# A change to a kernel

A Trainium2 kernel in Tile. Each change is traced through the code before it is run; then its result is given, and at the end why.

## The inputs

From the reference program:

~~~python
D_MODEL = 2048
BATCH = 1
SEQ = 256
DEPTH = 2
GRID_W = 64
CTX_LEN = 256
N_MIXERS = 3
EXPAND = 2
D_BRANCH = EXPAND * D_MODEL
FNET_GROUPS = 16
FNET_GROUP_DIM = D_BRANCH // FNET_GROUPS
ATTN_HEAD_DIM = 64
ATTN_Q_HEADS = D_BRANCH // ATTN_HEAD_DIM
ATTN_KV_HEADS = 8
ATTN_GROUP = ATTN_Q_HEADS // ATTN_KV_HEADS
WINDOW = 128
ATTN_BLOCK = 128
ROPE_BASE = 10000.0
GMLP_CHUNK = 128
GMLP_GROUPS = 16
GMLP_GROUP_DIM = D_BRANCH // GMLP_GROUPS
EPS = 1e-6
NEG_INF = -1e30
kernel_name = 'hybrid_fnet_swa_gmlp_prefix_dit'
_drawn_inputs = setup_inputs
def setup_inputs(seed: int = 0) -> dict:
    key = jax.random.key(seed)
    ks = jax.random.split(key, 18)
    n_of = [len(range(m, DEPTH, N_MIXERS)) for m in range(N_MIXERS)]
    kvw2 = 2 * ATTN_KV_HEADS * ATTN_HEAD_DIM
    def nrm(k, shape, s):
        return jax.random.normal(k, shape, jnp.float32) * s
    return {
        'x': nrm(ks[0], (BATCH, SEQ, D_MODEL), 1.0),
        'c': nrm(ks[1], (BATCH, D_MODEL), 1.0),
        'ctx': nrm(ks[2], (BATCH, CTX_LEN, D_MODEL), 1.0),
        'c_ctx': nrm(ks[3], (D_MODEL,), 1.0),
        'norm_g': 1.0 + nrm(ks[4], (DEPTH, D_MODEL), 0.02),
        'ada_w': nrm(ks[5], (DEPTH, D_MODEL, 3 * D_MODEL), 0.5 * D_MODEL ** -0.5),
        'ada_b': nrm(ks[6], (DEPTH, 3 * D_MODEL), 0.02),
        'w_out': nrm(ks[7], (DEPTH, D_BRANCH, D_MODEL), D_BRANCH ** -0.5),
        'fnet_w_in': nrm(ks[8], (n_of[0], D_MODEL, 2 * D_BRANCH), D_MODEL ** -0.5),
        'fnet_w_mix': nrm(ks[9], (n_of[0], FNET_GROUPS, FNET_GROUP_DIM, FNET_GROUP_DIM), FNET_GROUP_DIM ** -0.5),
        'attn_w_in': nrm(ks[10], (n_of[1], D_MODEL, 2 * D_BRANCH + kvw2), D_MODEL ** -0.5),
        'attn_sink': nrm(ks[11], (n_of[1], ATTN_Q_HEADS), 0.5),
        'gmlp_w_in': nrm(ks[12], (n_of[2], D_MODEL, 3 * D_BRANCH), D_MODEL ** -0.5),
        'gmlp_w_s': nrm(ks[13], (n_of[2], GMLP_GROUPS, GMLP_CHUNK, GMLP_CHUNK), GMLP_CHUNK ** -0.5),
        'gmlp_b_s': 1.0 + nrm(ks[14], (n_of[2], GMLP_GROUPS, GMLP_CHUNK), 0.02),
        'gmlp_ln_g': 1.0 + nrm(ks[15], (n_of[2], D_BRANCH), 0.02),
        'gmlp_ln_b': nrm(ks[16], (n_of[2], D_BRANCH), 0.02),
        'final_g': 1.0 + nrm(ks[17], (D_MODEL,), 0.02),
    }
def setup_inputs(seed=0):
    import zlib
    import numpy as np
    out = dict(_drawn_inputs(seed))
    spreads = {}
    factors = {'ctx': 4.084, 'norm_g': 8.0, 'ada_b': 4.499, 'attn_sink': 8.0, 'final_g': 2.823}
    for name, (base, spread) in spreads.items():
        noise = np.random.default_rng([zlib.crc32(name.encode()), seed]).standard_normal(out[name].shape)
        drawn = base * np.exp(spread * noise) if base else spread * noise
        out[name] = __import__('jax').numpy.asarray(drawn.astype(out[name].dtype))
    for name, factor in factors.items():
        out[name] = (out[name] * factor).astype(out[name].dtype)
    return out
~~~

## The kernel

This version passes the check below. Parts that the changes do not touch are left out, as marked.

~~~python
from contextlib import ExitStack, nullcontext
import numpy as np
import concourse.bass as bass
import concourse.tile as tile
from concourse import mybir
from concourse._compat import with_exitstack
from concourse.masks import make_identity
F32 = mybir.dt.float32
F32R = mybir.dt.float32r
AF = mybir.ActivationFunctionType
ALU = mybir.AluOpType
AX = mybir.AxisListType
P = 128
D = 2048
KT = D // P
DB = 4096
NB = DB // P
N = 256
G = 16
GD = 256
NE = 6
EPS = 1e-6
@with_exitstack
def tile_dit(ctx: ExitStack, tc: tile.TileContext, a: dict, out: bass.AP):
    nc = tc.nc
    V, S, PE, GP = nc.vector, nc.scalar, nc.tensor, nc.gpsimd
    const = ctx.enter_context(tc.tile_pool(name="const", bufs=1))
    rawp = ctx.enter_context(tc.tile_pool(name="raw", bufs=3))
    wsp = ctx.enter_context(tc.tile_pool(name="ws", bufs=6))
    actp = ctx.enter_context(tc.tile_pool(name="act", bufs=20))
    pp = ctx.enter_context(tc.tile_pool(name="ps", bufs=8, space=bass.MemoryType.PSUM))
    dram = ctx.enter_context(tc.tile_pool(name="dram", bufs=1, space=bass.MemoryType.DRAM))
    def psum():
        return pp.tile([P, 512], F32, tag="ps", name="ps")
    def raw(src, q=None):
        t = rawp.tile([P, D], F32, tag="raw", name="raw")
        n = src.shape[-1]
        last_dma[0] = (q or nc.sync).dma_start(t[:, :n], src).ins
        return t
    last_dma = [None]
    def act(dt=F32):
        return actp.tile([P, 512], dt, tag="act", name="act")
    def cload(name, shape, q=None, pool=const):
        t = pool.tile(shape, F32, tag=name, name=name)
        (q or nc.gpsimd).dma_start(t, a[name])
        return t
    def split(h, l, src):
        S.copy(h, src)
        V.tensor_tensor(l, src, h.bitcast(F32), op=ALU.subtract)
    def ws(name, dt=F32):
        return wsp.tile([P, 1024], dt, tag="ws", name=name)
    def half_split(t, i):
        h, l = ws("wh", F32R), ws("wl", F32R)
        cast[0] = S.copy(h, t[:, i * 1024 : (i + 1) * 1024]).ins
        V.tensor_tensor(l, t[:, i * 1024 : (i + 1) * 1024], h.bitcast(F32), op=ALU.subtract)
        return h, l
    cast = [None]
    def ws_split(t):
        return [half_split(t, i) for i in range(2)]
    def mm3(o, wh, wl, xh, xl, start, stop):
        PE.matmul(o, wh, xh, start=start, stop=False)
        PE.matmul(o, wh, xl, start=False, stop=False)
        return PE.matmul(o, wl, xh, start=False, stop=stop).ins
    epsd = const.tile([P, 1], F32, name="epsd")
    GP.memset(epsd, EPS)
    def root(r, v, t, src, bias=None, between=lambda: None):
        first = S.activation(t, src, AF.Sqrt, bias=epsd if bias is None else bias, scale=1.0 / D).ins
        vi = V.tensor_scalar(v, src, 1.0 / D, EPS if bias is None else bias, op0=ALU.mult, op1=ALU.add).ins
        with tc.issue_after(vi):
            between()
        V.reciprocal(r, t)
        V.tensor_tensor(t, r, r, op=ALU.mult)
        V.scalar_tensor_tensor(t, t, -0.5, v, op0=ALU.mult, op1=ALU.mult)
        return first, V.scalar_tensor_tensor(r, t, 1.5, r, op0=ALU.add, op1=ALU.mult).ins
    ident = const.tile([P, P], F32, name="ident")
    make_identity(nc, ident)
    ones = const.tile([P, 1], F32, name="ones")
    GP.memset(ones, 1.0)
    mhalf = const.tile([P, 4], F32, name="mhalf")
    GP.memset(mhalf, -0.5)
    def bcast_rows(r4, dst):
        o = psum()
        for t in range(4):
            PE.matmul(o[:, t * P : (t + 1) * P], r4[:, t : t + 1].broadcast_to([P, P]), ident, start=True, stop=True)
        S.copy(dst, o)
    gs0 = const.tile([P, KT, 2], F32, name="gs0")
    sh0 = const.tile([P, KT, 2], F32, name="sh0")
    gt0 = const.tile([P, KT, 2], F32, name="gt0")
    gs1 = const.tile([P, KT, 2], F32, name="gs1")
    sh1 = const.tile([P, KT, 2], F32, name="sh1")
    gt1 = const.tile([P, KT, 1], F32, name="gt1")
# ... lines 92 to 95 left out
    root_set = const.tile([P, 1], F32, name="root_set")
    S.activation(root_set, epsd, AF.Sqrt)
    sel = const.tile([P, 2], F32, name="sel")
    V.tensor_reduce(sel, ident.rearrange("p (c s) -> p s c", s=32)[:, 0:2, :], axis=AX.X, op=ALU.add)
    def load_uh(g, kh, ld=raw):
        v = ld(a["wu"][g, kh])[:, : 8 * 2 * 127].rearrange("p (k s c) -> p k s c", k=8, s=2)
        m = wsp.tile([P, 8, 127], F32, tag="ws", name="wm")
        V.tensor_tensor(m, v[:, :, 0, :], v[:, :, 1, :], op=ALU.subtract)
        V.tensor_tensor(v[:, :, 0, :], v[:, :, 0, :], v[:, :, 1, :], op=ALU.add)
        return v[:, :, 0, :], m
    def wf(name, dt=F32):
        return wfp.tile([P, 1024], dt, tag="wf", name=name)
    def split_uh(v, m, nms=("m", "p")):
        fl = {}
        for nm, t in [(nm, {"m": m, "p": v}[nm]) for nm in nms]:
            l, h = (wf(f"w{nm}{x}", F32R)[:, : 8 * 127].rearrange("p (k c) -> p k c", k=8) for x in "lh")
            split(h, l, t)
            fl[nm] = (h, l)
        return fl
    def raw_u(src):
        ucnt[0] += 1
        if ucnt[0] % 4:
            return raw(src)
        t = rawu.tile([P, D], F32, tag="rawu", name="rawu")
        nc.sync.dma_start(t[:, : src.shape[-1]], src)
        return t
    ucnt = [0]
    def load_u(g):
        return [split_uh(*f) for f in [load_uh(g, kh, raw_u) for kh in range(2)]]
    lay0 = ctx.enter_context(ExitStack())
    adap = lay0.enter_context(tc.tile_pool(name="ada", bufs=1))
    hxp = lay0.enter_context(tc.tile_pool(name="hx", bufs=14))
    c32 = adap.tile([P, KT, 32], F32, name="c32")
# ... lines 129 to 131 left out
    def hxt(dt=F32):
        return hxp.tile([P, 512], dt, tag="hx", name="hx")
    def h_tile(k):
        return hxt(F32R) if k in outer else act(F32R)
    r_bc = adap.tile([P, 512], F32, name="r_bc")
# ... lines 137 to 140 left out
    sx = sta.enter_context(tc.tile_pool(name="sx", reuse_waits="tile", bufs=1))
    zd = [dram.tile([P, 512], F32, name=f"zd{b}") for b in range(NE)]
    wu0 = []
    with tc.tile_pool(name="st", reuse_waits="tile", bufs=1, side="right") as st, ExitStack() as sts:
        dm = sx.tile([P, 2, N], F32, name="dm")
        ss = st.tile([P, 4, 4], F32, name="ss")
        rr = st.tile([P, 4], F32, name="rr")
        f0 = st.tile([P, KT, 2], F32, name="f0")
        sh16 = st.tile([P, KT, 2], F32, name="sh16")
# ... lines 150 to 152 left out
        def raw_st(src):
            n = ring[0] % ring[1]
            ring[0] += 1
            if n < 3:
                t = rawp.tile([P, D], F32, tag="raw", name="raw")
            elif n < 5:
                t = st.tile([P, D], F32, tag="raw2", name="raw2", bufs=2)
            else:
                t = r3[0].tile([P, D], F32, tag="raw3", name="raw3")
            load(t[:, : src.shape[-1]], src)
            return t
        def load(dst, src):
            with tc.issue_after(last_dma[0]) if last_dma[0] else nullcontext():
                last_dma[0] = nc.sync.dma_start(dst, src).ins
        extp = []
        def ext(dt=F32):
            return extp[0].tile([P, 512], dt, tag="ext", name="ext")
# ... lines 170 to 174 left out
        def ada_load(n):
            i, which, kg = strips[n]
            adat[n] = raw_st(a["awp"][which, i, kg])
        for t in range(4):
            xn.append(sx.tile([P, D], F32, tag="xn", name="xn", bufs=4))
# ... lines 180 to 186 left out
        def pinned():
            return tc.issue_after(pe_end[0]) if pe_end[0] else nullcontext()
        def square(t, n=2, b=0):
            w = 2048 // n
            for c, f in enumerate((S, V)):
                dump = wsp.tile([P, 1024], F32, tag="ws", name="dump")[:, 0:w]
                x = xn[t][:, (b + c) * w : (b + c + 1) * w]
                o = ss[:, t, b + c : b + c + 1]
                if f is S:
                    S.activation(dump, x, AF.Square, accum_out=o)
                else:
                    V.tensor_tensor_reduce(dump, x, x, 1.0, 0.0, ALU.mult, ALU.add, o)
        def norm(s, between=lambda: None, under=lambda: None):
            q = slice(2 * s, 2 * s + 2)
            s2 = st.tile([P, 2], F32, name=f"s2{s}")
            with tc.issue_after(rend[0]) if s else nullcontext():
                V.tensor_reduce(s2, ss[:, q, 0 : 2 if s else 4], axis=AX.X, op=ALU.add)
            v, r, t = (st.tile([P, 2], F32, name=f"r{n}{s}") for n in "vrt")
            chain = root(r, v, t, s2, None, between)[1]
            dh = sx.tile([P, 2, N], F32R, name=f"dh{s}")
            dl = sx.tile([P, 2, N], F32R, name=f"dl{s}")
# ... lines 208 to 217 left out
        def xsplit(t, c):
            h, l = (sx.tile([P, 512], F32R, tag=f"xs{j}", name=f"xs{j}", bufs=4) for j in range(2))
            split(h, l, xn[t][:, c * 512 : (c + 1) * 512])
            xs[t, c] = (h, l)
        def dft(s, c):
            xv = [xs.pop((2 * s + tt, c)) for tt in range(2)]
            dh, dl = dd[s]
            for kp in (2 * c, 2 * c + 1):
                o = psum()
                for kk in range(2):
                    for tt in range(2):
                        q = slice((kp % 2) * N + kk * P, (kp % 2) * N + (kk + 1) * P)
                        pe_end[0] = mm3(o[:, kk * N : (kk + 1) * N], xv[tt][0][:, q], xv[tt][1][:, q], dh[:, tt, :], dl[:, tt, :], tt == 0, tt == 1)
                rawx[kp][s] = act()
                S.copy(rawx[kp][s], o)
        xT = [[None, None] for _ in range(8)]
        def turn_x(s, kps):
            o = {kp: psum() for kp in kps}
            for tt in range(2):
                for kp in kps:
                    for kk in range(2):
                        pe_end[0] = PE.transpose(o[kp][:, kk * N + tt * P : kk * N + (tt + 1) * P], xn[2 * s + tt][:, (2 * kp + kk) * P : (2 * kp + kk + 1) * P], ident).ins
            return o
        def copy_x(s, kp, o):
            xT[kp][s] = hxt() if kp < 4 else act()
            if kp % 2:
                S.copy(xT[kp][s], o)
            else:
                V.tensor_copy(xT[kp][s], o)
        def x_load(kp):
            t = xT[kp][1] = hxt()
            load(t.rearrange("p (k n) -> p k n", k=2), a["xT"][:, 2 * kp : 2 * kp + 2, N : 2 * N])
# ... lines 250 to 264 left out
        def rows_of(which):
            r = st.tile([P, 512], F32, tag="rows", name="rows")
            S.copy(r, oa.pop(which))
            return r
        def turn():
# ... lines 270 to 276 left out
            mod = st.tile([P, 4, 2], F32, tag="mod", name="mod")
# ... lines 278 to 284 left out
        def z_load(i):
            if i:
                t = [wf("wr"), wf("wr"), (ws if i == 2 else wf)("wr")]
            else:
                t = [sx.tile([P, D], F32, tag="xn", name="xn", bufs=4) for _ in range(2)]
                t = [t[0][:, 0:1024], t[0][:, 1024:2048], t[1][:, 0:1024]]
            for j in range(2):
                load(t[j], a["wz0"][i, :, j * 1024 : (j + 1) * 1024])
            load(t[2].rearrange("p (b c) -> p b c", b=NE - 4), a["wz"][0 : NE - 4, :, i * 512 : (i + 1) * 512].rearrange("b p c -> p b c"))
            return t
        def z_split(i, t):
            h, l = ((wf if i % 2 else ws)(n, F32R) for n in ("wh", "wl"))
            split(h, l, t)
            return h, l
        def z_w(i, t, half):
            p = z_split(i, t[half])
            if half == 0:
                q = z_split(i, t[2])
                zb[i] = [tuple(x[:, b * 512 : (b + 1) * 512] for x in q) for b in range(NE - 4)]
            for j in (2 * half, 2 * half + 1):
                zw[4 * i + j] = [
                    *(tuple(t[:, (j % 2) * 512 + b * P : (j % 2) * 512 + (b + 1) * P] for t in p) for b in range(4)),
                    *(tuple(t[:, j * P : (j + 1) * P] for t in q) for q in zb[i]),
                ]
# ... lines 309 to 311 left out
        def z_x(k):
            h, l = (ext(F32R), ext(F32R)) if k else (hxt(F32R), hxt(F32R))
            for s in range(2):
                q = slice(s * N, (s + 1) * N)
                t = xT[k // 2][s][:, (k % 2) * N : (k % 2 + 1) * N]
                V.scalar_tensor_tensor(t, t, gs0[:, k, s : s + 1], r_bc[:, q], op0=ALU.mult, op1=ALU.mult)
                S.activation(h[:, q], t, AF.Identity, bias=sh0[:, k, s : s + 1])
                z_l[k] = V.scalar_tensor_tensor(l[:, q], t, sh0[:, k, s : s + 1], h[:, q].bitcast(F32), op0=ALU.add, op1=ALU.subtract).ins
            zx[k] = (h, l)
        def z_step(k, bs=range(NE)):
            if not zo:
                zo.extend(psum() for _ in range(NE))
            with pinned():
                for b in bs:
                    pe_end[0] = mm3(zo[b], *zw[k][b], *zx[k], k == 0, k == KT - 1)
            if NE - 1 in bs:
                zx.pop(k)
# ... lines 329 to 408 left out
        wfp = us.enter_context(tc.tile_pool(name="wfp", reuse_waits="tile", bufs=8))
        extp.append(sts.enter_context(tc.tile_pool(name="extp", reuse_waits="tile", bufs=10, side="right")))
        r3.append(sts.enter_context(tc.tile_pool(name="raw3", reuse_waits="tile", bufs=1, side="right")))
        ub = us.enter_context(tc.tile_pool(name="ub", reuse_waits="tile", bufs=1))
        ch = ub.tile([P, 4, P], F32R, name="ch")
        cl = ub.tile([P, 4, P], F32R, name="cl")
        ring[:] = 0, 6
        for i in range(4):
            for j in range(4):
# ... lines 418 to 436 left out
                if i == 2 and j == 2:
                    cst = wsp.tile([P, 4, P], F32, tag="ws", name="cst")
# ... lines 439 to 450 left out
    uc = us.enter_context(tc.tile_pool(name="uc", reuse_waits="tile", bufs=2, side="right"))
    mk = cload("mk", [96, G], pool=adap)
    wsr = wsp.tile([P, 512], F32, tag="ws", name="wsr")
# ... lines 454 to 459 left out
    ua = us.enter_context(tc.tile_pool(name="ua", reuse_waits="tile", bufs=2))
    def load_m(g):
        m = uc.tile([P, 2, GD], F32, tag="m", name="m", bufs=1) if g else wsp.tile([P, 2, GD], F32, tag="ws", name="m")
        (nc.scalar if g else nc.gpsimd).dma_start(m, a["wm"][g])
        mt = wsp.tile([P, 2, GD], F32, tag="ws", name="mt")
        lr = uc.tile([P, 2, GD], F32R, tag="ml", name="ml")
        mh = uc.tile([P, 2, GD], F32R, tag="mh", name="mh")
# ... lines 467 to 477 left out
        pqh = ua.tile([P, 512], F32R, tag="pqh", name="pqh")
        pql = ua.tile([P, 512], F32R, tag="pql", name="pql")
        split(pqh, pql, o)
        sp = ua.tile([96, GD], F32R, tag="sp", name="sp")
# ... lines 482 to 485 left out
    fd = [dram.tile([P, 512], F32, name=f"fd{b}") for b in range(NB)]
    rawu = us.enter_context(tc.tile_pool(name="rawu", reuse_waits="tile", bufs=1))
    up = us.enter_context(tc.tile_pool(name="up", reuse_waits="tile", bufs=2))
    asp = up.tile([96, 2, 130], F32R, name="asp", bufs=1)
    for g in range(G):
        w = load_u(g) if g else wu0
        if g == 0:
            am = []
            for i in range(2):
                mh = up.tile([P, 2, P], F32R, name=f"mh{i}", bufs=1)
                ml = up.tile([P, 2, P], F32R, name=f"ml{i}", bufs=1)
# ... lines 497 to 502 left out
        oa = {}
        def part(xs, ks=range(KT)):
            for nm, c0, c1 in xs:
                if nm not in oa:
                    oa[nm] = psum()[0:127, 0 : 2 * (c1 - c0)].rearrange("p (s j) -> p s j", s=2)
            for k in ks:
                for nm, c0, c1 in xs:
                    wh, wl = w[k // 8][nm]
                    h, l = hx[k]
                    mm3(oa[nm], wh[:, k % 8, :], wl[:, k % 8, :], h[:, :, c0:c1], l[:, :, c0:c1], k == 0, k == KT - 1)
# ... lines 513 to 517 left out
        if g == 0:
# ... lines 519 to 522 left out
            osl = up.tile([32, 2, 130], F32, name="osl", bufs=1)
            S.copy(osl, o2[32:64])
            osp = up.tile([32, 2, 130], F32, name="osp", bufs=1)
# ... lines 526 to 537 left out
        ph = up.tile([127, 2, 130], F32R, tag="aph", name="aph")
        pl = up.tile([127, 2, 130], F32R, tag="apl", name="apl")
        split(ph, pl, oa["p"])
        def mix(g=g, mh=mh, ml=ml, ph=ph, pl=pl, pqh=pqh, pql=pql, sp=sp):
            for db in range(2):
# ... lines 543 to 551 left out
                gsb = up.tile([P, 2, P], F32, tag="gsb", name="gsb")
                S.copy(gsb, gv)
                ft = up.tile([P, 2, N], F32, tag="ft", name="ft")
# ... lines 555 to 561 left out
    def ada_done(i):
        layer, which, dst = ((0, 2, gt0), (1, 1, gs1), (1, 0, sh1), (1, 2, gt1))[i]
        ns = dst.shape[-1]
        V.tensor_tensor(dst, acc[:, i, 0, :, 0:ns], acc[:, i, 1, :, 0:ns], op=ALU.add)
        V.tensor_tensor(dst, dst, adab[:, layer, which, :, 0:ns], op=ALU.add)
        if (layer, which) == (1, 1):
            V.scalar_tensor_tensor(dst, dst, 1.0, ng[:, 1], op0=ALU.add, op1=ALU.mult)
    def ada_jobs():
        for pieces in ((0,), (1, 2, 3)):
            for kh in range(2):
                cb = adat.tile([P, 2, 1024], F32, tag="cb", name="cb")
# ... lines 573 to 589 left out
    adat = lay0.enter_context(tc.tile_pool(name="adat", bufs=1))
    junk = adat.tile([P, 1024], F32, name="junk")
    acc = adat.tile([P, 4, 2, KT, 2], F32, name="acc")
    with tc.tile_pool(name="yp", reuse_waits="tile", bufs=32) as ypool:
        ys = []
        for b in range(NB):
            y = ypool.tile([P, 512], F32, tag="y", name="y")
# ... lines 597 to 599 left out
        def make_hs(k):
            xt = act()
            hs_end[2] = nc.gpsimd.dma_start(xt, a["xT"][:, k, :]).ins
            h, l = h_tile(k), h_tile(k)
            for s in range(2):
                q = slice(s * N, (s + 1) * N)
                t = xt[:, q]
                V.scalar_tensor_tensor(t, t, gs0[:, k, s : s + 1], r_bc[:, q], op0=ALU.mult, op1=ALU.mult)
                hs_end[1] = S.activation(h[:, q], t, AF.Identity, bias=sh0[:, k, s : s + 1]).ins
                hs_end[0] = V.scalar_tensor_tensor(l[:, q], t, sh0[:, k, s : s + 1], h[:, q].bitcast(F32), op0=ALU.add, op1=ALU.subtract).ins
            hs.append((h, l))
        with tc.tile_pool(name="zp", reuse_waits="tile", bufs=2) as zp:
            def z_out(b, o):
                y = ys[b]
                z = zp.tile([P, 512], F32, tag="z", name="z")
                S.activation(z, o, AF.Silu)
                V.tensor_tensor(y, y, z, op=ALU.mult)
                if b >= NE + 4:
                    with tc.issue_after(hs_end[0]) if b < NE + 8 else nullcontext():
                        for _ in range(2 if b % 4 == 2 else 1):
                            next(ada)
            o4 = [psum() for _ in range(4)]
            for kg in range(4):
                wr = rawp.tile([P, D], F32, tag="raw", name="raw")
# ... lines 624 to 641 left out
            for b in range(NE):
                z = zp.tile([P, 512], F32, tag="z", name="z")
# ... lines 644 to 658 left out
        def y_split0(i):
            for j in range(2):
                h, l = hxt(F32R), hxt(F32R)
                split(h, l, ys[i % 16 * 2 + j])
                yy[i, j] = (h, l)
# ... lines 664 to 686 left out
        for i in range(32):
# ... lines 688 to 700 left out
            if i == 31:
                kv_raw = raw(a["wkv"][0])
                kv_h = wsp.tile([P, 1024], F32R, tag="ws", name="wh")
                kv_l = wsp.tile([P, 1024], F32R, tag="ws", name="wl")
                kv_w.append(S.copy(kv_h, kv_raw[:, 0:1024]).ins)
            if i == 24:
                S.activation(junk[:, 0:1], epsd, AF.Sqrt)
# ... lines 708 to 713 left out
    x1d = dram.tile([2, P, D], F32, name="x1d")
    gated = dram.tile([1, D], F32, name="gated")
    vd = dram.tile([8, 32, 16, P], F32, name="vd")
    def x1_turn(tb, c):
        o = psum()
        for j in range(4):
            p_end[0] = PE.transpose(o[:, j * P : (j + 1) * P], x1[c * 4 + j][:, tb * P : (tb + 1) * P], ident).ins
        turned.append((tb, c, o))
    def x1_out(tb, c, o):
        t = act()
        S.copy(t, o)
        nc.scalar.dma_start(x1d[tb, :, c * 512 : (c + 1) * 512], t)
    p_end, turned = [None], []
    o = psum()
    p_end[0] = PE.transpose(o[0:KT, 0:P], gt1.rearrange("p k s -> p (k s)"), ident).ins
    gr = const.tile([KT, P], F32, name="gr")
    with tc.issue_after(sq_end[0]):
        S.copy(gr, o[0:KT, 0:P])
    nc.gpsimd.dma_start(gated.rearrange("o (k p) -> (o k) p", p=P), gr)
    for c in range(2):
# ... lines 734 to 744 left out
    qr, qv, qt = (const.tile([P, 4], F32, name=f"q{n}") for n in "rvt")
    with tc.issue_after(add_end[0]):
        add_end[0] = V.tensor_tensor(kv_l, kv_raw[:, 0:1024], kv_h.bitcast(F32), op=ALU.subtract).ins
    with tc.issue_after(add_end[0]):
        rooted, q_end = root(qr, qv, qt, o.rearrange("p (t c) -> p t c", c=64)[:, 0:4, 0])
# ... lines 750 to 757 left out
    for s in range(2):
        o = psum()[:, 0:N]
        for t in range(2):
            with tc.issue_after(p_end[0]):
                p_end[0] = PE.matmul(o[:, t * P : (t + 1) * P], qr[:, 2 * s + t : 2 * s + t + 1].broadcast_to([P, P]), ident, start=True, stop=True).ins
        spread = S.copy(r_bc1[:, s * N : (s + 1) * N], o).ins
        rows1.append(o)
    with tc.issue_after(p_end[0]):
# ... lines 766 to 768 left out
    l1c = ctx.enter_context(tc.tile_pool(name="l1c", reuse_waits="tile", bufs=1))
# ... lines 770 to 772 left out
    nsink = l1c.tile([P, 64], F32, name="nsink")
    V.tensor_scalar(nsink, sink, -1.0, None, op0=ALU.mult)
    def roped(dst, src, tb, pool, tag="rt", eng=V):
        t2 = pool.tile([P, 512], F32, tag=tag, name="rt")
        sv = src.rearrange("p (h d) -> p h d", d=64)
        eng.tensor_tensor(dst.rearrange("p (h d) -> p h d", d=64), sv, rope[:, 0, tb, :].unsqueeze(1).broadcast_to([P, 8, 64]), op=ALU.mult)
        s4 = src.rearrange("p (h a t i) -> p h a t i", a=2, t=2, i=16)
        t4 = t2.rearrange("p (h a t i) -> p h a t i", a=2, t=2, i=16)
        sn = rope[:, 1, tb, :].rearrange("p (a t i) -> p a t i", a=2, t=2)
        for t in range(2):
            eng.tensor_tensor(t4[:, :, :, t, :], s4[:, :, :, 1 - t, :], sn[:, :, t, :].unsqueeze(1).broadcast_to([P, 8, 2, 16]), op=ALU.mult)
        eng.tensor_tensor(dst, dst, t2, op=ALU.add)
    with tc.tile_pool(name="h1", reuse_waits="tile", bufs=16) as h1p:
        hx1 = []
        kT = []
        with tc.tile_pool(name="kvp", reuse_waits="tile", bufs=2) as kvp:
            hc1 = []
            for k in range(KT):
                hx = h1p.tile([P, 512], F32R, tag="h1", name="h1")
                hc = kvp.tile([P, 512], F32R, tag="h1c", name="h1c", bufs=16)
                t = kvp.tile([P, 512], F32, tag="ht", name="ht")
                for s, h in ((0, hx), (1, hc)):
                    q = slice(s * N, (s + 1) * N)
                    V.scalar_tensor_tensor(t[:, q], x1[k][:, q], gs1[:, k, s : s + 1], r_bc1[:, q] if k else rows1[s], op0=ALU.mult, op1=ALU.mult)
                    hx_act = S.activation(h[:, 0:N], t[:, q], AF.Identity, bias=sh1[:, k, s : s + 1]).ins
                    hx_end = V.scalar_tensor_tensor(h[:, N : 2 * N], t[:, q], sh1[:, k, s : s + 1], h[:, 0:N].bitcast(F32), op0=ALU.add, op1=ALU.subtract).ins
                if k == 0:
                    hx_first = (hx_end, hx_act)
# ... lines 801 to 821 left out
            for tb in range(4):
                for half in range(2):
                    t = kvp.tile([P, 4, 2, 64], F32R, tag="v", name="v", bufs=3)
                    src = o[tb][1][:, half * 256 : (half + 1) * 256].rearrange("p (h d) -> p h d", d=64)
                    split(t[:, :, 0, :], t[:, :, 1, :], src)
                    for g in range(4):
                        dst = vd[half * 4 : half * 4 + 4, :, tb * 4 + g, :].rearrange("h j c -> j h c")
                        nc.gpsimd.dma_start(dst, t[g * 32 : g * 32 + 32].rearrange("p h s d -> p h (s d)").bitcast(F32))
                t = kvp.tile([P, 512], F32, tag="kr", name="kr", bufs=4)
                if tb < 2:
                    roped(t, o[tb][0], tb, kvp)
                else:
                    S.copy(t, o[tb][0])
                kr.append(t)
            for hp in range(4):
# ... lines 837 to 839 left out
                t = act()
                S.copy(t, o)
                kT.append(t)
        y1 = []
        raw1, fin = [None], []
        oA, curw, kg1, yh = [], [None], [0], []
        with tc.tile_pool(name="at", reuse_waits="tile", bufs=2) as at:
# ... lines 847 to 849 left out
            def w1_next():
                n = kg1[0]
                kg1[0] += 1
                if n % 2 == 0:
                    raw1[0] = raw(a["wo1a"][n // 2])
                return half_split(raw1[0], n % 2)
            def y_split(k):
                if 16 <= k < 20:
                    t = act(F32R)
                else:
                    t = (h1p if k < 16 else fin[0]).tile([P, 512], F32R, tag="h1" if k < 16 else "ys", name="ys", bufs=16)
                split(t[:, 0:N], t[:, N : 2 * N], y1[k // 2][:, (k % 2) * N : (k % 2 + 1) * N])
                yh.append(t)
            def o1_step(k, os_, wh, wl):
                while len(yh) <= min(k + (6 if k < 12 else 2), NB - 1) and (len(yh) < 20 or fin):
                    y_split(len(yh))
                for tb in range(2):
                    mm3(os_[tb], yh[k][:, tb * P : (tb + 1) * P], yh[k][:, N + tb * P : N + (tb + 1) * P], wh, wl, k == 0, k == NB - 1)
            now, posts, turns = [-1], [], {}
            def prep_kk(hk):
                kkh = at.tile([P, 512], F32R, tag="kkh", name="kkh")
                kkl = at.tile([P, 512], F32R, tag="kkl", name="kkl")
                b = (hk % 2) * 64
                src = kT[hk // 2][b : b + 64, :]
                with tc.issue_after(kk_hold[0]) if hk < 2 else nullcontext():
                    for c in (0, 64):
                        S.copy(kkh[c : c + 64, :], src)
                for c in (0, 64):
                    (GP if hk else V).tensor_tensor(kkl[c : c + 64, :], src, kkh[b : b + 64, :].bitcast(F32), op=ALU.subtract)
                kk[hk] = (kkh, kkl)
            def finish_q(hk, oq):
                qr = []
                for tb in range(2):
# ... lines 883 to 885 left out
                    else:
                        t0 = act()
                        S.copy(t0, oq[tb])
                        roped(t, t0, tb, actp, "act", GP)
                    qr.append(t)
                if now[0] < 0:
                    prep_kk(hk)
                    for p2 in range(2):
                        defer.append(lambda p2=p2: q_cast(hk, p2, q_turn(p2, qr)))
                else:
                    posts.append((now[0] + 2, lambda: prep_kk(hk)))
                    for p2 in range(2):
                        turns[now[0] + 3 + p2] = lambda p2=p2: (hk, p2, q_turn(p2, qr))
            def q_turn(p2, qr):
                o = psum()
                for pr in range(2):
                    for tb in range(2):
                        c = (p2 * 2 + pr) * P
                        PE.transpose(o[:, (pr * 2 + tb) * P : (pr * 2 + tb + 1) * P], qr[tb][:, c : c + P], ident)
                return o
            def q_cast(hk, p2, o):
                qa = at.tile([P, 512], F32R, tag="qa", name="qa", bufs=3)
                qb = at.tile([P, 512], F32R, tag="qb", name="qb", bufs=3)
                S.copy(qa[0:64, :], o[0:64, :])
                S.copy(qb[64:128, :], o[64:128, :])
                V.tensor_tensor(qa[64:128, :], o[0:64, :], qa[0:64, :].bitcast(F32), op=ALU.subtract)
                V.tensor_tensor(qb[0:64, :], o[64:128, :], qb[64:128, :].bitcast(F32), op=ALU.subtract)
                qq[hk, p2] = (qa, qb)
            def units():
                order = [("q", 0)]
                for hk in range(8):
                    if hk < 7:
                        order.append(("q", hk + 1))
                    order += [("z", b) for b in range(hk * 4, hk * 4 + 4)]
                for kind, n in order:
                    if kind == "q":
                        oq = []
                        for kg in range(4):
                            for i in range(2):
                                yield kind, n, kg * 2 + i, oq
                    else:
                        oz = []
                        for i in range(2):
                            yield kind, n, i, oz
                for k in range(14):
                    yield "o", k // 2, k % 2, None
            ulist = list(units())
            raws1 = {}
            pos = [0]
            def prep(u):
                kind, n, i, _ = u
                if kind == "o":
                    if i == 1:
                        return None
                    return w1_next()
                src = (kind, n, i // 2)
                if src not in raws1:
                    raws1[src] = raw(a["wq"][n, i // 2] if kind == "q" else a["wz1"][n])
                return half_split(raws1[src], i % 2)
            ready = {}
            def w_cast(n):
                if n >= len(ulist) or n in ready:
                    return
                kind, b, i, _ = ulist[n]
                if kind == "o":
                    if i:
                        ready[n] = ready[n - 1]
                        return
                    if b % 2 == 0:
                        raw1[0] = raw(a["wo1a"][b // 2])
                    t, i = raw1[0], b % 2
                    kg1[0] = b + 1
                else:
                    src = (kind, b, i // 2)
                    if src not in raws1:
                        raws1[src] = raw(a["wq"][b, i // 2] if kind == "q" else a["wz1"][b])
                    t, i = raws1[src], i % 2
                h = ws("wh", F32R)
                cast[0] = S.copy(h, t[:, i * 1024 : (i + 1) * 1024]).ins
                ready[n] = [h, None, t[:, i * 1024 : (i + 1) * 1024]]
            def w_low(n):
                if n < len(ulist) and ready[n][1] is None:
                    ready[n][1] = ws("wl", F32R)
                    V.tensor_tensor(ready[n][1], ready[n][2], ready[n][0].bitcast(F32), op=ALU.subtract)
            def w_prep(n):
                w_cast(n)
                w_low(n)
            def emit_unit():
                if pos[0] >= len(ulist):
                    return
                kind, n, i, o = ulist[pos[0]]
                w = ready.pop(pos[0])[:2]
                if pos[0] == 3:
                    kk_hold.append(cast[0])
                pos[0] += 1
                if kind == "o":
                    if n == 0 and i == 0:
                        oA.extend([psum(), psum()])
                    o1_step(n * 2 + i, oA, *(t[:, i * 512 : (i + 1) * 512] for t in w))
                    return
                wh, wl = w
                if kind == "q":
                    if i == 0:
                        o += [psum(), psum()]
                    for j in range(2):
                        k = i * 2 + j
                        q = slice(j * 512, (j + 1) * 512)
                        for tb in range(2):
                            mm3(o[tb], hx1[k][:, tb * P : (tb + 1) * P], hx1[k][:, N + tb * P : N + (tb + 1) * P], wh[:, q], wl[:, q], k == 0, k == KT - 1)
                    if i == 7:
                        post(lambda: finish_q(n, o))
                else:
                    if i == 0:
                        o.append(psum())
                    for k in range(i * 8, i * 8 + 8):
                        q = slice((k % 8) * P, (k % 8 + 1) * P)
                        mm3(o[0][:, 0:N], wh[:, q], wl[:, q], hx1[k][:, 0:N], hx1[k][:, N : 2 * N], k == 0, k == KT - 1)
                    if i == 1:
                        post(lambda: finish_z(n, o[0][:, 0:N]))
            def post(f):
                if now[0] < 0:
                    f()
                else:
                    posts.append((now[0] + 1, f))
            def finish_z(n, o):
                if n % 2 == 0:
                    szs[n // 2] = at.tile([P, 2, N], F32, tag="th", name="th")
                th = szs[n // 2][:, n % 2, :]
                S.activation(th, o, AF.Tanh, scale=0.5)
                V.scalar_tensor_tensor(th, th, 1.0, o, op0=ALU.add, op1=ALU.mult)
                zdone.add(n)
                emit_y(n // 2)
            zdone = set()
            def emit_y(quad):
                if not {2 * quad, 2 * quad + 1} <= zdone or quad not in obs:
                    return
                y1.append(act())
                V.scalar_tensor_tensor(y1[quad], obs.pop(quad).rearrange("p b n -> p (b n)"), 0.5, szs.pop(quad).rearrange("p b n -> p (b n)"), op0=ALU.mult, op1=ALU.mult)
            pts, hds = {}, {}
            def s_max(i):
                hk, blk, hh = i // 8, i // 2, i % 2
                p2, pr = (blk % 4) // 2, blk % 2
                kkh, kkl = kk[hk]
                q2 = qq[hk, p2][hh]
                mx = at.tile([P, 2], F32, tag="mx", name="mx")
                so = []
# ... lines 1032 to 1039 left out
            def s_exp(i):
                mx, so = hds[i]
                pt = at.tile([P, 2, 512], F32, tag="p", name="p")
                sm = at.tile([P, 2], F32, tag="sm", name="sm")
                es = at.tile([P, 2], F32, tag="es", name="es")
                for tb in range(2):
                    S.activation(pt[:, tb, :], so[tb], AF.Exp, bias=mx[:, tb : tb + 1], scale=-1.0, accum_out=sm[:, tb : tb + 1])
                S.activation(es, mx, AF.Exp, bias=sink[:, i : i + 1])
                hds[i] = pt, sm, es
            def s_norm(i):
                pt, sm, es = hds.pop(i)
                V.tensor_tensor(sm, sm, es, op=ALU.add)
                V.reciprocal(sm, sm)
                for tb in range(2):
                    S.activation(pt[:, tb, :], pt[:, tb, :], AF.Copy, scale=sm[:, tb : tb + 1])
                pts[i] = pt
            ph, pl = (at.tile([P, 16, 4, 2, 32], F32R, tag=n, name=n, bufs=1) for n in ("ph", "pl"))
            vrep = [None]
            def load_v(hk):
                vrep[0] = at.tile([P, 16, P], F32R, tag="vr", name="vr", bufs=1)
                for b in range(4):
                    nc.gpsimd.dma_start(vrep[0][b * 32 : b * 32 + 32].bitcast(F32), vd[hk])
            def head(i):
                c = i % 2 * 2 + i // 2 % 2
                return ph[:, :, c], pl[:, :, c]
            def x_turn(i):
                t = at.tile([P, 2, 512], F32, tag="pt", name="pt", bufs=1)
                V.transpose(t.rearrange("p t n -> p (t n)"), pts.pop(i).rearrange("p t n -> p (t n)"))
                pts[i] = t.rearrange("p t (b i) -> p b t i", i=32)
            def x_high(i):
                S.copy(head(i)[0], pts[i])
            def x_low(i):
                h, l = head(i)
                V.tensor_tensor(l, pts.pop(i), h.bitcast(F32), op=ALU.subtract)
            def stage_o(quad):
                oo = [psum() for _ in range(4)]
                for b in range(16):
                    for x in (pl, ph):
                        for g in range(4):
                            q = slice(g * 32, g * 32 + 32)
                            PE.matmul(oo[g][:, 0:N], vrep[0][q, b, :], x[q, b].rearrange("p c t i -> p (c t i)"), start=b == 0 and x is pl, stop=b == 15 and x is ph)
                return oo
            def evac_o(quad, oo):
                ob = obs[quad] = at.tile([P, 2, N], F32, tag="ob", name="ob", bufs=1)
                for g in range(4):
                    t = at.tile([64, N], F32, tag="ot", name="ot", bufs=1)
                    S.copy(t, oo[g][64:128, 0:N])
                    for hh in range(2):
                        dst, src, add = (x.rearrange("p (b t i) -> p b t i", b=2, t=2) if n else x.rearrange("p b (t g i) -> p b t g i", t=2, g=4)[:, :, :, g, :] for n, x in enumerate((ob[hh * 64 : hh * 64 + 64], oo[g][0:64, hh * P : hh * P + P], t[:, hh * P : hh * P + P])))
                        V.tensor_tensor(dst, src, add, op=ALU.add)
                emit_y(quad)
            for i in range(10):
                w_prep(pos[0])
                w_prep(pos[0] + 1)
                emit_unit()
                if i >= 8 and defer:
                    defer.pop(0)()
            load_v(0)
            w_prep(pos[0])
            w_prep(pos[0] + 1)
            engines = {mybir.EngineType.PE, mybir.EngineType.DVE, mybir.EngineType.Activation}
            share = (1, 2, 2, 3)
            def run_posts():
                for p in [p for p in posts if p[0] <= now[0]]:
                    posts.remove(p)
                    p[1]()
            with tc.manual_schedule(engines=engines):
                w_cast(pos[0] + 2)
                for i in range(65):
                    now[0], m, on = i, share[i % 4] if i < 64 else 4, i < 64
                    turned = None
                    if on:
                        s_max(i)
                    if i in turns:
                        turned = turns.pop(i)()
                    if on:
                        s_exp(i)
                    if i:
                        x_low(i - 1)
                    if on:
                        s_norm(i)
                    w_prep(pos[0] + 2)
                    if turned:
                        q_cast(*turned)
                    run_posts()
                    emit_unit()
                    oo = stage_o(i // 4 - 1) if i % 4 == 0 and i else None
                    if on:
                        x_turn(i)
                    if m > 1:
                        w_prep(pos[0] + 2)
                    if on:
                        x_high(i)
                    if m > 1:
                        emit_unit()
                    for _ in range(m - 2):
                        w_prep(pos[0] + 2)
                        emit_unit()
                    if oo:
                        posts.append((i + 1, lambda q=i // 4 - 1, oo=oo: evac_o(q, oo)))
                        if i % 8 == 0 and on:
                            load_v(i // 8)
                    w_cast(pos[0] + 2)
                now[0] += 1
                run_posts()
        with tc.tile_pool(name="fin", reuse_waits="tile", bufs=1) as fp:
            fin.append(fp)
            gbc = fp.tile([P, D], F32, name="gbc")
# ... lines 1148 to 1153 left out
            fg = fp.tile([P, D], F32, name="fg")
            nc.gpsimd.dma_start(fg, a["fg"].broadcast_to([P, D]))
            ss = fp.tile([P, 10], F32, name="ss")
            def evac(tb, cb, o):
                q, t, x = slice(cb * 512, (cb + 1) * 512), act(), x2[tb][cb]
                V.tensor_tensor(t, o, gbc[:, q], op=ALU.mult)
                V.tensor_tensor(x, x, t, op=ALU.add)
                S.activation(t, x, AF.Square, accum_out=ss[:, tb * 4 + cb : tb * 4 + cb + 1])
                if cb < 3:
                    GP.tensor_tensor(x, x, fg[:, q], op=ALU.mult)
            def part(tb, j, o):
                q, t, x = slice(1536 + j * 256, 1792 + j * 256), act()[:, 0:256], x2[tb][3][:, j * 256 : (j + 1) * 256]
                V.tensor_tensor(t, o, gbc[:, q], op=ALU.mult)
                V.tensor_tensor(x, x, t, op=ALU.add)
                S.activation(t, x, AF.Square, accum_out=ss[:, 8 + j : 9 + j])
            def known(tb, w, src, b):
                t = fp.tile([P, 1], F32, tag=f"kn{w}{tb}", name="kn")
                if w > 1:
                    V.tensor_reduce(t, src, axis=AX.X, op=ALU.add)
                    src = t
                u = fp.tile([P, 1], F32, tag=f"ku{w}{tb}", name="ku")
                V.tensor_scalar(u, src, 1.0 / D, b, op0=ALU.mult, op1=ALU.add)
                return u
# ... lines 1177 to 1196 left out
            def step(k, tb, wh, wl, q=slice(0, 512)):
                mm3(o[tb][:, q], yh[k][:, tb * P : (tb + 1) * P], yh[k][:, N + tb * P : N + (tb + 1) * P], wh[:, q], wl[:, q], k == 0, k == (NB - 1, NB - 5)[tb])
            def finish(tb, col, base):
                r, v, t = (fp.tile([P, 1], F32, name=f"f{n}{tb}") for n in "rvt")
                root(r, v, t, ss[:, col : col + 1], base)
                for c in (2, 0, 3, 1):
                    t = x2[tb][c]
                    if c == 3:
                        V.scalar_tensor_tensor(t, t, r, fg[:, c * 512 : (c + 1) * 512], op0=ALU.mult, op1=ALU.mult)
                    elif c == 2:
                        V.tensor_scalar(t, t, r, None, op0=ALU.mult)
                    else:
                        S.activation(t, t, AF.Copy, scale=r)
                    (nc.scalar if tb and c == 1 else nc.sync).dma_start(out[tb * P : (tb + 1) * P, c * 512 : (c + 1) * 512], t)
# ... lines 1211 to 1241 left out
            for j in range(2):
                oh = psum()[:, 0:256]
                for i, (k, (wh, wl)) in enumerate(held[-4:]):
                    q = slice(j * 256, (j + 1) * 256)
                    mm3(oh, yh[k][:, P : 2 * P], yh[k][:, N + P : 2 * N], wh[:, q], wl[:, q], i == 0, i == 3)
                part(1, j, oh)
                if j == 0:
                    last = known(1, 1, ss[:, 8:9], base[1][:, 0:1])
            finish(1, 9, last)
def _perm():
    j = np.arange(N)
    return np.where(j <= 128, j, 384 - j)
def _tables():
# ... lines 1255 to 1271 left out
    inv = np.float32(10000.0) ** (-np.arange(16, dtype=np.float32) / np.float32(16))
    pos = np.stack([np.floor(tok / 64), tok % 64], 1)
    an = (pos[:, :, None] * inv[None, None, :]).astype(f64)
    cs = np.stack([np.cos(an), np.cos(an)], 2).reshape(N, 64)
    sn = np.stack([-np.sin(an), np.sin(an)], 2).reshape(N, 64)
# ... lines 1277 to 1284 left out
def _layout(i):
# ... lines 1286 to 1291 left out
    m["xT"] = ac(xp.T.reshape(KT, P, 512).transpose(1, 0, 2))
    feat = lambda v: v.reshape(v.shape[:-1] + (-1, P))
    m["cc"] = ac(np.stack([i["c"][0].reshape(KT, P), i["c_ctx"].reshape(KT, P)], -1).transpose(1, 0, 2))
    b = i["ada_b"].reshape(2, 3, KT, P).transpose(3, 0, 1, 2)
# ... lines 1296 to 1327 left out
_OUT = (N, D)
def kernel(**inputs):
    import concourse.bacc as bacc
    from concourse.bass_utils import run_bass_kernel_spmd
    inputs = {k: np.asarray(v) for k, v in inputs.items()}
    arrays = _layout(inputs)
    nc = bacc.Bacc("TRN2", target_bir_lowering=False, num_devices=1)
    aps = {k: nc.dram_tensor(f"in_{k}", v.shape, F32, kind="ExternalInput").ap() for k, v in arrays.items()}
    out = nc.dram_tensor("out_0", _OUT, F32, kind="ExternalOutput").ap()
    with tile.TileContext(nc, schedule_with_timeline_sim=True) as tc:
        tile_dit(tc, aps, out)
    r = run_bass_kernel_spmd(nc, [{f"in_{k}": v for k, v in arrays.items()}], core_ids=[0])
    return r.results[0]["out_0"][np.argsort(_perm())][None]
~~~

## The check

Each version is built for the chip and then run in the instruction-level simulator with its race detector on. The run must end, and the outputs must be finite and agree with the reference within bounds. A version can fail by a data race, a semaphore race, a deadlock, NaN or inf, wrong values, a read of memory that it has not written, or a refusal by the build. The simulator fills memory that was never written with NaN and refuses most reads of bytes that still belong to an earlier tile. Tile gives a tile its slot at its first write; tiles of one tag take their slots in the order in which the code first writes them, while other ready work may be reordered; a deadlock over slots is found when the kernel is built.

## Change 1, to the kernel above

~~~diff
--- before.py
+++ after.py
@@ -865,7 +865,7 @@
                     y_split(len(yh))
                 for tb in range(2):
                     mm3(os_[tb], yh[k][:, tb * P : (tb + 1) * P], yh[k][:, N + tb * P : N + (tb + 1) * P], wh, wl, k == 0, k == NB - 1)
-            now, posts, turns = [-1], [], {}
+            now, posts, rests, turns = [-1], [], [], {}
             def prep_kk(hk):
                 kkh = at.tile([P, 512], F32R, tag="kkh", name="kkh")
                 kkl = at.tile([P, 512], F32R, tag="kkl", name="kkl")
@@ -908,9 +908,11 @@
                 qb = at.tile([P, 512], F32R, tag="qb", name="qb", bufs=3)
                 S.copy(qa[0:64, :], o[0:64, :])
                 S.copy(qb[64:128, :], o[64:128, :])
-                V.tensor_tensor(qa[64:128, :], o[0:64, :], qa[0:64, :].bitcast(F32), op=ALU.subtract)
-                V.tensor_tensor(qb[0:64, :], o[64:128, :], qb[64:128, :].bitcast(F32), op=ALU.subtract)
+                def low():
+                    V.tensor_tensor(qa[64:128, :], o[0:64, :], qa[0:64, :].bitcast(F32), op=ALU.subtract)
+                    V.tensor_tensor(qb[0:64, :], o[64:128, :], qb[64:128, :].bitcast(F32), op=ALU.subtract)
                 qq[hk, p2] = (qa, qb)
+                second(low)
             def units():
                 order = [("q", 0)]
                 for hk in range(8):
@@ -1012,9 +1014,16 @@
                     szs[n // 2] = at.tile([P, 2, N], F32, tag="th", name="th")
                 th = szs[n // 2][:, n % 2, :]
                 S.activation(th, o, AF.Tanh, scale=0.5)
-                V.scalar_tensor_tensor(th, th, 1.0, o, op0=ALU.add, op1=ALU.mult)
-                zdone.add(n)
-                emit_y(n // 2)
+                def rest():
+                    V.scalar_tensor_tensor(th, th, 1.0, o, op0=ALU.add, op1=ALU.mult)
+                    zdone.add(n)
+                    emit_y(n // 2)
+                second(rest)
+            def second(f):
+                if now[0] < 0:
+                    f()
+                else:
+                    rests.append((now[0], f))
             zdone = set()
             def emit_y(quad):
                 if not {2 * quad, 2 * quad + 1} <= zdone or quad not in obs:
@@ -1081,13 +1090,19 @@
                 return oo
             def evac_o(quad, oo):
                 ob = obs[quad] = at.tile([P, 2, N], F32, tag="ob", name="ob", bufs=1)
+                def part(g, hh, c):
+                    dst = ob[hh * 64 : hh * 64 + 64].rearrange("p b (t g i) -> p b t g i", t=2, g=4)[:, :, :, g, :]
+                    return dst, oo[g][c : c + 64, hh * P : hh * P + P].rearrange("p (b t i) -> p b t i", b=2, t=2)
                 for g in range(4):
-                    t = at.tile([64, N], F32, tag="ot", name="ot", bufs=1)
-                    S.copy(t, oo[g][64:128, 0:N])
                     for hh in range(2):
-                        dst, src, add = (x.rearrange("p (b t i) -> p b t i", b=2, t=2) if n else x.rearrange("p b (t g i) -> p b t g i", t=2, g=4)[:, :, :, g, :] for n, x in enumerate((ob[hh * 64 : hh * 64 + 64], oo[g][0:64, hh * P : hh * P + P], t[:, hh * P : hh * P + P])))
-                        V.tensor_tensor(dst, src, add, op=ALU.add)
-                emit_y(quad)
+                        S.copy(*part(g, hh, 64))
+                def rest():
+                    for g in range(4):
+                        for hh in range(2):
+                            dst, src = part(g, hh, 0)
+                            V.tensor_tensor(dst, src, dst, op=ALU.add)
+                    emit_y(quad)
+                second(rest)
             for i in range(10):
                 w_prep(pos[0])
                 w_prep(pos[0] + 1)
@@ -1099,9 +1114,9 @@
             w_prep(pos[0] + 1)
             engines = {mybir.EngineType.PE, mybir.EngineType.DVE, mybir.EngineType.Activation}
             share = (1, 2, 2, 3)
-            def run_posts():
-                for p in [p for p in posts if p[0] <= now[0]]:
-                    posts.remove(p)
+            def run(jobs):
+                for p in [p for p in jobs if p[0] <= now[0]]:
+                    jobs.remove(p)
                     p[1]()
             with tc.manual_schedule(engines=engines):
                 w_cast(pos[0] + 2)
@@ -1119,29 +1134,35 @@
                     if on:
                         s_norm(i)
                     w_prep(pos[0] + 2)
+                    run(rests)
                     if turned:
                         q_cast(*turned)
-                    run_posts()
+                    run(posts)
                     emit_unit()
                     oo = stage_o(i // 4 - 1) if i % 4 == 0 and i else None
                     if on:
                         x_turn(i)
+                    for k in range(1, m):
+                        w_cast(pos[0] + 2 + k - 1)
                     if m > 1:
                         w_prep(pos[0] + 2)
                     if on:
                         x_high(i)
                     if m > 1:
                         emit_unit()
+                    run(rests)
                     for _ in range(m - 2):
                         w_prep(pos[0] + 2)
                         emit_unit()
                     if oo:
-                        posts.append((i + 1, lambda q=i // 4 - 1, oo=oo: evac_o(q, oo)))
+                        evac_o(i // 4 - 1, oo)
                         if i % 8 == 0 and on:
                             load_v(i // 8)
                     w_cast(pos[0] + 2)
                 now[0] += 1
-                run_posts()
+                run(posts)
+                now[0] += 1
+                run(rests)
         with tc.tile_pool(name="fin", reuse_waits="tile", bufs=1) as fp:
             fin.append(fp)
             gbc = fp.tile([P, D], F32, name="gbc")
~~~

### Trace

1. Hunks in order.
 - `rests` is a new list.
 - `q_cast` wraps its two PSUM-reading subtracts (`qa`, `qb`) in `low`, passed to `second`.
 - `finish_z` does the same with its multiply, `zdone.add` and `emit_y`.
 - `second` runs at once if `now[0] < 0`, else appends to `rests`.
 - `evac_o` drops tag `ot`. ACT copies the upper halves of `oo` straight into `ob`; DVE later adds the lower halves in place.
 - `run(jobs)` replaces `run_posts`. The loop gains two `run(rests)` calls and up to `m-1` early `w_cast` calls on tag `ws`. `evac_o` is called at the end of iteration i instead of through `posts`. The tail drains both lists.

2. Names. `second` is defined after `q_cast` and `finish_z` but before `for i in range(10)`, the first place where emitted units or `defer` can call them. It is bound in time. `low` and `rest` close over per-call locals, so no loop variable is shared. `part` is local to `evac_o`.

3. Shapes and operands in `evac_o`. `ob` is [P,2,256], and 256 = t2·g4·i32. Fixing g gives [64,2,2,32]. `oo[g][c:c+64, hh*P:hh*P+P]` is 128 columns = b2·t2·i32, the same shape. The ACT copy reads PSUM partitions 64..127 and writes 0..63 or 64..127; the removed copy already shifted 64 to 0. The add takes `src` from PSUM at partition 0 and `dst` from SBUF at 0 or 64. Is the start mismatch a hazard? The Trainium skill (VectorE page) ties the hang and the refusal to SBUF inputs starting apart; here only one input is SBUF. Output and second input are the same pattern, so the in-place add is element for element. At most one input is PSUM.

4. Can `emit_y` use `ob` before the adds? `obs[quad]` is set in `evac_o`, before `rest`. At i=4, rests from `finish_z` were appended in `run(posts)` and drained by the second `run(rests)`, which stands above `evac_o(i // 4 - 1, oo)`. The only entry left is the evacuation's own, which runs at i=5 in the first `run(rests)`, ahead of `run(posts)`. At i=64 the list keeps order: evacuation rest (stamp 64) precedes anything stamped 65, and `now` reaches 66 before `run(rests)`. No premature use exists.

5. Order of `y1.append` against `y1[quad]`. Units: q0 0-7, q1 8-15, z0..z3 16-23, q2 24-31, and so on; z28..z31 are 120-127 and o is 128-141, 142 in all. Ten go before the loop; each four iterations take 8. z1 ends in unit 19 (i=5), finishing at 6. z3 ends in unit 23 (i=7), finishing at 8. z5 ends in unit 35 (i=13), finishing at 14. Adds finish at 5, 9, 13, 17. So y0 is at 6, y1 at 9, y2 at 14, y3 at 17: ascending. The last is y15 in the tail, before `fin`. `ob` (bufs=1) is rewritten at i=8, after y0 at 6; at 12, after y1 at 9. `th` (two slots) turns over at 4, 7, 12, each predecessor being consumed two pairs earlier.

6. Query tiles. q1's last unit 15 is emitted at i=3, `finish_q` runs at 4, so `turns` holds 7 and 8. `low` for the turn at 7 runs in the second `run(rests)` of i=7, before `s_max(8)` needs `qq[1, 0]`. `qq[1, 1]` is turned at 8 and needed at 12. The lines inside `s_max` are left out; the call order is enough.

7. Tag `ws`, 6 slots. At the top of a trip units p, p+1 are full and p+2 has `wh`: 5. `w_prep` makes 6; emitting p leaves 4. With m=2: `wh` p+3, then `wl` p+3 makes 6. With m=3 (i=3): `w_cast` of p+3 and p+4 fills 6, and `w_low(p+3)` wants a seventh before unit p+1 is emitted in the code. Does that deadlock? That DVE subtract waits for PE's matmuls of p+1, which sit on another queue. Those need weights already made, `hx1`, and a PSUM tile. A cycle would need p+1's PSUM slot to depend on a DVE read placed after that subtract; step 8 counts this.

8. PSUM, 8 banks, at the m=3 trips.
 - i=7: p=23 and p+1=24 opens q2 with two tiles. Held until later DVE work are the turn (`low`), z2 (its rest) and z3 (finishes at 8): 3. `s_exp(7)` read this trip's `so` earlier on ACT; even counted, taking two banks, the total is 3+2+2 = 7.
 - i=3: p+1=16 opens z0 with one; q1 holds two. Small.
 - i=11: q2's two plus z4's one, likewise.
 
 A free slot exists each time, since the allocator takes from a free pool, so no cycle closes. For p+4's `wh`, its slot comes from p, emitted earlier. Raw tiles: p+3 is even, so p+3 and p+4 share one raw.

9. Do the o units make it worse? At i=59, p+1=128 runs `y_split` for k 0..6 inside its emission, DVE work after `w_low(130)`. That would be a cycle if `w_low(130)` lacked a slot. But 128 and 129 share one pair (`ready[n] = ready[n - 1]`), so the live tiles are 2, then `wh` 130, then `wl` 130: 4. No wait arises. `ready[n - 1]` always exists because the early casts go in ascending n. At i=64, n≥142 returns.

10. PSUM at `stage_o`. i=8: q2 2, the turn 1, z3 1, `oo` 4: 8, once `s_exp(8)` has freed `so`, which precedes it on ACT. `low` and z3's rest on DVE need nothing later from PE, and free two banks for `s_max(9)`. At i=9 the total is `oo` 4, q2 2, `so` 2: 8, no further allocation in that trip before the evacuation rest. At i=60: `oA` 2, z31 1, `oo` 4: 7. Fits.

11. ACT and DVE both read `oo` banks and both touch `ob`; Tile orders same-bank and overlapping accesses, and program order puts the copies first. The PSUM page's collision rule is thereby kept.

12. Weighing. No printed line yields a wrong value or unwritten read. The riskiest new access is the seventh `ws` tile at i%4==3, closed by PE unit p+1 needing only finished weights and a free bank. A builder stricter than per-engine order is the remaining doubt, together with the mixed start partitions of the add. The forecast is a pass.

Verdict before the run: it passes the check (chance of passing: 80 in 100).

### Result

The version passed the check.

## Why change 1 passed

A near version was refused by the build:

~~~text
AssertionError: tensor_tensor: in0 and in1 cannot both be in PSUM; an instruction reads at most one non-scalar input from PSUM (copy one to SBUF first)
  line 1129, in tile_dit: run(rests)
  line 1112, in run: p[1]()
  line 1149, in <lambda>: rests.append((i + 1, lambda q=i // 4 - 1, oo=oo: evac_o(q, oo)))
  line 1096, in evac_o: V.tensor_tensor(dst, src, add, op=ALU.add)
~~~

From that version to this one:

~~~diff
--- before.py
+++ after.py
@@ -1024,5 +1024,5 @@
                     f()
                 else:
-                    rests.append((now[0] + 1, f))
+                    rests.append((now[0], f))
             zdone = set()
             def emit_y(quad):
@@ -1091,9 +1091,17 @@
             def evac_o(quad, oo):
                 ob = obs[quad] = at.tile([P, 2, N], F32, tag="ob", name="ob", bufs=1)
+                def part(g, hh, c):
+                    dst = ob[hh * 64 : hh * 64 + 64].rearrange("p b (t g i) -> p b t g i", t=2, g=4)[:, :, :, g, :]
+                    return dst, oo[g][c : c + 64, hh * P : hh * P + P].rearrange("p (b t i) -> p b t i", b=2, t=2)
                 for g in range(4):
                     for hh in range(2):
-                        dst, src, add = (x.rearrange("p (b t i) -> p b t i", b=2, t=2) if n else x.rearrange("p b (t g i) -> p b t g i", t=2, g=4)[:, :, :, g, :] for n, x in enumerate((ob[hh * 64 : hh * 64 + 64], oo[g][0:64, hh * P : hh * P + P], oo[g][64:128, hh * P : hh * P + P])))
-                        V.tensor_tensor(dst, src, add, op=ALU.add)
-                emit_y(quad)
+                        S.copy(*part(g, hh, 64))
+                def rest():
+                    for g in range(4):
+                        for hh in range(2):
+                            dst, src = part(g, hh, 0)
+                            V.tensor_tensor(dst, src, dst, op=ALU.add)
+                    emit_y(quad)
+                second(rest)
             for i in range(10):
                 w_prep(pos[0])
@@ -1143,9 +1151,10 @@
                     if m > 1:
                         emit_unit()
+                    run(rests)
                     for _ in range(m - 2):
                         w_prep(pos[0] + 2)
                         emit_unit()
                     if oo:
-                        rests.append((i + 1, lambda q=i // 4 - 1, oo=oo: evac_o(q, oo)))
+                        evac_o(i // 4 - 1, oo)
                         if i % 8 == 0 and on:
                             load_v(i // 8)
~~~

The place most exposed is the add in `evac_o`. Both halves of `oo[g]` lie in PSUM, and the change removes the SBUF tile `ot` that held the upper half. What keeps it legal is `S.copy(*part(g, hh, 64))`: ACT moves partitions 64..127 into `ob`, and `V.tensor_tensor(dst, src, dst, op=ALU.add)` then reads one PSUM input and one SBUF input in place.

The near version passed `oo[g][64:128, ...]` directly as `add`, beside `oo[g][0:64, ...]`. The build refused it: "in0 and in1 cannot both be in PSUM". The original kernel met the rule through `S.copy(t, oo[g][64:128, 0:N])`.

The rule is in the message and also on the PSUM page, which says that a second PSUM input of a VectorE instruction reads as zeros on the chip with no error.

The delay holds as well. `evac_o` runs after the trip's second `run(rests)`, so its `rest` runs in the first `run(rests)` of the next trip (after the trip i=64, in the tail's `run(rests)`), and `emit_y` stands inside it, after the eight adds. The query `low`, stamped `now[0]`, runs in the second call of its own trip, before the next `s_max`. A delay of one trip, as in the near version's `now[0] + 1`, was not run.

The trace in hindsight. The forecast was right. Step 3 decided it: it checked that the new add has "At most one input is PSUM", the rule on which the near version was refused. Step 4 closed the order of adds and `emit_y`. The unit ranges, the `ws` count of six plus a seventh, and the bank totals of 7 and 8 recount. The pass settles step 12's two doubts for the build and simulator: the seventh `ws` tile makes no cycle, and the add with its output at partition 64 and PSUM input at 0 is accepted. Step 6 says that the lines inside `s_max` are left out, but its first lines are printed, among them the read `q2 = qq[hk, p2][hh]`, and they bear that step out. Steps 8 and 10 lean partly on the lines of `s_max` that are left out; its two `so` tiles are inferred from `s_exp`.

To carry over. When a change removes a copy that fed a VectorE two-input instruction from PSUM, check that one tensor input still lies in SBUF. When the second half of a job is deferred, check that the call publishing its result moved with it.
